# A change to a kernel

A Trainium2 kernel in raw Bass. Each change is traced through the code before it is run; then its result is given, and at the end why.

## The inputs

From the reference program:

~~~python
D_MODEL = 1024
BATCH = 1
SEQ = 256
DEPTH = 2
BRANCH_W = D_MODEL // 2
N_BRANCH = 3
SB_HDIM = 64
SB_HEADS = BRANCH_W // SB_HDIM
SB_QBLOCK = 128
MB_HDIM = 64
MB_HEADS = BRANCH_W // MB_HDIM
MB_BLOCK = 256
MB_TOPK = 3
MB_QCHUNK = 16
ROPE_THETA = 500000.0
ROPE_DIM = MB_HDIM // 4
ML_HEADS = 4
ML_HDIM = BRANCH_W // ML_HEADS
ML_CHUNK = 64
CONV_W = 4
N_GROUPS = 4
EXPERTS_PER_GROUP = 8
N_EXPERTS = N_GROUPS * EXPERTS_PER_GROUP
EXPERT_TOPK = 2
D_EXPERT = D_MODEL // 4
RMS_EPS = 1e-6
P_IN = 10 * BRANCH_W + 2 * ML_HEADS + N_BRANCH * D_MODEL
kernel_name = "hybrid_sb_moba_mlstm_hmoe"
_drawn_inputs = setup_inputs
def setup_inputs(seed: int = 0) -> dict:
    key = jax.random.key(seed)
    ks = jax.random.split(key, 20)
    def nrm(k, shape, scale):
        return jax.random.normal(k, shape, jnp.float32) * scale
    x = nrm(ks[0], (BATCH, SEQ, D_MODEL), 1.0)
    start = jax.random.randint(ks[1], (BATCH,), 0, 4096, dtype=jnp.int32)
    positions = (start[:, None] + jnp.arange(SEQ, dtype=jnp.int32)[None, :]).astype(jnp.int32)
    norm1_g = 1.0 + nrm(ks[2], (DEPTH, D_MODEL), 0.02)
    w_in = nrm(ks[3], (DEPTH, D_MODEL, P_IN), D_MODEL ** -0.5)
    qn_g = 1.0 + nrm(ks[4], (DEPTH, MB_HDIM), 0.02)
    kn_g = 1.0 + nrm(ks[5], (DEPTH, MB_HDIM), 0.02)
    conv_w = nrm(ks[6], (DEPTH, CONV_W, 2 * BRANCH_W), CONV_W ** -0.5)
    i_bias = nrm(ks[7], (DEPTH, ML_HEADS), 0.1)
    f_bias = jnp.linspace(3.0, 6.0, ML_HEADS, dtype=jnp.float32)[None, :] + nrm(ks[8], (DEPTH, ML_HEADS), 0.1)
    ml_gate_b = jnp.concatenate([i_bias, f_bias], axis=-1)
    w_branch = nrm(ks[9], (DEPTH, N_BRANCH, BRANCH_W, D_MODEL), BRANCH_W ** -0.5)
    w_out = nrm(ks[10], (DEPTH, D_MODEL, D_MODEL), D_MODEL ** -0.5)
    norm2_g = 1.0 + nrm(ks[11], (DEPTH, D_MODEL), 0.02)
    w_rg = nrm(ks[12], (DEPTH, D_MODEL, N_GROUPS), D_MODEL ** -0.5)
    b_rg = nrm(ks[13], (DEPTH, N_GROUPS), 0.01)
    w_re = nrm(ks[14], (DEPTH, D_MODEL, N_EXPERTS), D_MODEL ** -0.5)
    b_re = nrm(ks[15], (DEPTH, N_EXPERTS), 0.01)
    w1 = nrm(ks[16], (DEPTH, N_EXPERTS, D_MODEL, D_EXPERT), D_MODEL ** -0.5)
    w3 = nrm(ks[17], (DEPTH, N_EXPERTS, D_MODEL, D_EXPERT), D_MODEL ** -0.5)
    w2 = nrm(ks[18], (DEPTH, N_EXPERTS, D_EXPERT, D_MODEL), D_EXPERT ** -0.5)
    return {"x": x, "positions": positions, "norm1_g": norm1_g, "w_in": w_in,
            "qn_g": qn_g, "kn_g": kn_g, "conv_w": conv_w, "ml_gate_b": ml_gate_b,
            "w_branch": w_branch, "w_out": w_out, "norm2_g": norm2_g,
            "w_rg": w_rg, "b_rg": b_rg, "w_re": w_re, "b_re": b_re,
            "w1": w1, "w3": w3, "w2": w2}
def setup_inputs(seed=0):
    import zlib
    import numpy as np
    out = dict(_drawn_inputs(seed))
    spreads = {}
    factors = {'qn_g': 3.537, 'kn_g': 6.375, 'b_rg': 8.0, 'b_re': 6.714}
    for name, (base, spread) in spreads.items():
        noise = np.random.default_rng([zlib.crc32(name.encode()), seed]).standard_normal(out[name].shape)
        drawn = base * np.exp(spread * noise) if base else spread * noise
        out[name] = jnp.asarray(drawn.astype(out[name].dtype))
    for name, factor in factors.items():
        out[name] = (out[name] * factor).astype(out[name].dtype)
    return out
~~~

## The kernel

This version passes the check below. Parts that the changes do not touch are left out, as marked.

~~~python
from contextlib import ExitStack
import numpy as np
import concourse.bass as bass
from concourse import mybir
ALU = mybir.AluOpType
ACT = mybir.ActivationFunctionType
AX = mybir.AxisListType
F32 = mybir.dt.float32
F32R = mybir.dt.float32r
BF16 = mybir.dt.bfloat16
I32 = mybir.dt.int32
P = 128
SEQ, D = 256, 1024
DEPTH = 2
NT = SEQ // P
NK = D // P
W = D // 2
NC = W // P
HD = 64
HEADS = W // HD
ML_HEADS = 4
# ... lines 22 to 26 left out
NG, NE, FE = 4, 32, D // 4
NR = NG + NE
EPG = NE // NG
CHUNK = 512
COL_IF = 10 * W
COL_GATE = COL_IF + 2 * ML_HEADS
SLOTS = 32
MAX_ROUNDS = SEQ // SLOTS
BATCH = 8
HALF = BATCH // 2
BATCHES = NE // BATCH
PAIRS = NE // 2
# ... lines 39 to 48 stand in the diff
INDEX = {name: i for i, (name, _) in enumerate(CHUNKS)}
BIG = [(n, c) for n, c in CHUNKS if n != "if"]
STREAM = [("in", c) for _, c in BIG] + [("branch", b) for b in range(3)] + [("out", n) for n in range(2)]
PLACE = {n: i for i, (n, _) in enumerate(BIG)}
FIRST_BRANCH, FIRST_OUT = len(BIG), len(BIG) + 3
MIX_UNITS, MIX_PARTS = 2 * len(STREAM), PARTS * len(STREAM)
# ... lines 55 to 60 left out
class Chain:
    def __init__(self, eng, sem):
        self.eng, self.sem, self.n = eng, sem, 0
    def mark(self, ins):
        self.n += 1
        ins.then_inc(self.sem, 1)
        return self.n
    def until(self, n):
        self.eng.wait_ge(self.sem, n)
    def after(self, ins):
        self.until(self.mark(ins))
# ... lines 72 to 80 left out
        engines = (nc.sync, nc.scalar, nc.vector, nc.gpsimd, nc.tensor)
# ... lines 82 to 85 left out
class Region:
    def __init__(self, nc, at, end):
        self.nc, self.at, self.end = nc, at, end
    def sb(self, name, shape, dt=F32):
        tile = self.nc.alloc_sbuf_tensor_at(name, shape, dt, offset=self.at)
        self.at += -(-int(np.prod(shape[1:])) * (2 if dt == BF16 else 4) // 32) * 32
        assert self.at <= self.end, (name, self.at, self.end)
        return tile
    def part(self, size):
        self.at += size
        assert self.at <= self.end, (self.at, self.end)
        return Region(self.nc, self.at - size, self.at)
    def again(self):
        return Region(self.nc, self.at, self.end)
def tensors(nc, ctx):
# ... lines 101 to 104 left out
    end = nc.sbuf_usable_end // 32 * 32
    ctx.enter_context(nc.sbuf_tensor("arena", [P, (end - base) // 4], F32))
    whole = Region(nc, base, end)
    sb = whole.sb
    t.x = sb("x_res", [P, NT, D])
    t.ident, t.trineg, t.tri = (sb(n, [P, P]) for n in ("ident", "trineg", "tri"))
    t.neg_mask, t.ones, t.negones = (sb(n, [P, P]) for n in ("neg_mask", "ones", "negones"))
    t.eps, t.junk = sb("eps", [P, 1]), sb("junk", [P, 1])
    t.fold, t.index, t.index_i = sb("fold", [P, SLOTS]), sb("index", [P, NE]), sb("index_i", [P, NE], I32)
    t.slot_no = sb("slot_no", [P, SLOTS])
    t.in_group, t.in_group_i = sb("index_in_group", [P, NE]), sb("index_in_group_i", [P, NE], I32)
    t.pos_i, t.pos, t.freq = sb("pos_i", [P, NT], I32), sb("pos", [P, NT]), sb("freq", [P, ROT])
# ... lines 117 to 128 stand in the diff
    one = whole.part(36960)
    sb = one.again().sb
# ... lines 131 to 137 left out
    sb = one_b.sb
    units_one = sb("units_over_attention", [P, 4, UNIT])
    t.act1, t.u = sb("silu_h1", [P, 2, SLOTS]), sb("h3_weighted", [P, 2, SLOTS])
    t.lg = sb("logits", [P, NT, NR])
# ... lines 142 to 147 left out
    t.A = sb("assigned", [P, NT, NE], BF16)
    t.most = sb("most_tokens", [P, 2])
# ... lines 150 to 152 left out
    branches = r.sb("branchT_parts", [P, 3, 2, NC, SEQ], F32R)
    t.brT = [branches[:, :, part] for part in range(2)]
    gates_at = r.at
# ... lines 156 to 161 stand in the diff
    once_XT1 = r.again().sb("unit_over_XT1", [P, UNIT])
    XT1 = r.sb("XT1", [P, NK, BATCH * SLOTS])
    t.wif, t.ifT = r.again().sb("w_if", [P, NK, SLOTS]), Region(nc, r.at + 1024, two.end).sb("if_by_feature", [P, SEQ])
    units_gate = r.sb("unit_over_gates", [P, UNIT])
    t.xs = r.again().sb("scaled_x", [P, NT, D])
    once_y = r.again().sb("unit_over_y", [P, UNIT])
    t.yhi, t.ylo = r.sb("y_hi", [P, D], F32R), r.sb("y_lo", [P, D], F32R)
    spare = r.again()
    xn_first.append(r.sb("xn_first_lo", [P, D], F32R))
# ... lines 171 to 177 stand in the diff
    t.ring_a_at = [10, 11, 6, 8]
    three = whole.again()
    sb = three.again().sb
    t.ta, t.tb, t.tw = sb("attn_a", [P, 4, 384]), sb("attn_b", [P, 4, 384]), sb("attn_w", [P, 4, 384])
    t.convw, t.convr = sb("conv_w", [P, 4 * 2 * NC]), sb("conv_rows", [4 * 2 * NC, P])
    sb = spare.sb
# ... lines 184 to 191 left out
    r = three.again()
# ... lines 193 to 200 stand in the diff
    t.ps_a = ctx.enter_context(nc.psum_tensor("ps_a", [P, 4, 512], F32))
# ... lines 202 to 222 left out
    pos_in, sq_done, rs_ready, ach = (ph.sem(n) for n in ("positions_loaded", "sum_sq_done", "rstd_ready", "act_chain"))
# ... lines 224 to 284 left out
    ch, v = chain, nc.vector
# ... lines 286 to 291 left out
    big = float(1.5 * 2 ** 23)
# ... lines 293 to 295 left out
        ch.after(v.scalar_tensor_tensor(out=t.ang[:, :, :], in0=t.turn[:, :, :], scalar=-c,
                                        in1=t.ang[:, :, :], op0=ALU.mult, op1=ALU.add))
    ch.after(v.tensor_scalar(t.turn[:, :, :], t.ang[:, :, :], np.pi / 2, -two_pi, ALU.is_gt, ALU.mult))
    ch.after(v.scalar_tensor_tensor(out=t.turn[:, :, :], in0=t.ang[:, :, :], scalar=np.pi / 2,
                                    in1=t.turn[:, :, :], op0=ALU.add, op1=ALU.add))
# ... lines 301 to 303 left out
def layer(nc, t, d, l):
    ph = Phase(nc, f"l{l}")
    S = ph.sem
    last_layer = l == DEPTH - 1
# ... lines 308 to 320 left out
    hi_ready, lo_ready, part_used = S("high_ready"), S("low_ready"), S("part_used")
# ... lines 322 to 335 left out
    ml_s, ml_p, ml_pt, ml_w, ml_o, ml_e, sig = (S(n) for n in (
        "ml_scores", "ml_probs", "ml_probsT", "ml_probsT_copied", "ml_out", "ml_out_ready", "gates_ready"))
    merged, xm_added, ml_prod = S("merged"), S("x_mixed"), S("ml_product")
# ... lines 339 to 349 stand in the diff
    unit_in = [S(f"unit_in{i}") for i in range(len(t.once) + len(t.ring))]
    unit_used, y_first = S("unit_used"), S("y_first_half")
    sel_ready, selw_ready = S("select_ready"), S("weighted_ready")
    rows_given, rows_act, rows_dve = S("first_rows_given"), S("first_rows_act"), S("first_rows_dve")
# ... lines 354 to 357 left out
    esq_done, esum_ready, next_rs = S("next_sum_sq"), S("next_sum_sq_both"), S("next_rstd")
# ... lines 359 to 361 left out
    of_a_round = [unit_used, y_first, sel_ready, selw_ready, rows_given, rows_act, rows_dve, first_given, first_taken,
                  given, taken, h_copied, silu_h, hid_ready, yhi_done, ylo_done, s_done, s_last, x_added, round_over,
# ... lines 364 to 370 stand in the diff
    order, used, steps = [], [], []
# ... lines 372 to 387 left out
    def use_bank(p):
        nonlocal banks, gathers
        n = p // HALF
        i = gathers - n * len(STEPS)
        if n + 1 < BATCHES and i < len(STEPS):
            steps.append(("gather", (n + 1, i, banks)))
            banks += 1
            gathers += 1
    for p in range(PAIRS):
# ... lines 397 to 399 left out
        else:
            use_bank(p)
            outputs(p - 1)
# ... lines 403 to 432 stand in the diff
        @block.sync
        def _(sp):
            def after_branch(b):
                sp.wait_ge(part_used, PARTS * (FIRST_BRANCH + b + 1))
            def split_last(u):
                sp.wait_ge(lo_ready, 2 * (u + 1))
# ... lines 439 to 479 stand in the diff
                    for src, dst in [
# ... lines 481 to 485 left out
                        sp.dma_start(dst, src).then_inc(smalls, 16)
# ... lines 487 to 489 left out
                if u == MIX_RING + 16:
                    sp.dma_start(t.g2T[:, :], d.norm2_g[l].rearrange("(k p) -> p k", p=P),
                                 allow_slow_non_contiguous=True).then_inc(router_in, 16)
                    for src, dst in [
# ... lines 494 to 498 left out
                        sp.dma_start(dst, src).then_inc(router_in, 16)
                sp.wait_ge(lo_ready, 2 * (u - MIX_RING + 1))
                mixer_unit(sp, t, d, l, u, slot_in[u % MIX_RING])
                units_ahead(u)
# ... lines 503 to 511 stand in the diff
                        sp.sem_clear(s)
# ... lines 513 to 516 left out
            if not last_layer:
                load_gain1(sp, t, d, l + 1)
                for u in range(MIX_RING):
                    sp.wait_ge(unit_used, max(c for n, c in enumerate(used) if place_of(n) == ONCE + t.ring_a_at[u]))
# ... lines 521 to 529 left out
        def _(pool):
# ... lines 531 to 541 left out
        def _(pe):
# ... lines 543 to 549 left out
            def part(i):
                pe.wait_ge(hi_ready, i + 1)
                pe.wait_ge(lo_ready, i + 1)
                return mix_buf(whi, i), mix_buf(wlo, i)
# ... lines 554 to 691 left out
            def ml_out():
                pe.wait_ge(ml_w, 1)
                pe.wait_ge(proj_copied, INDEX["mlv"] + 1)
                for c in range(NC):
                    mm(psA[:, c, 0:256], mlv[:, 0, c * P:(c + 1) * P], tw[:, c, 0:256], start=True, stop=False,
                       skip_group_check=True)
# ... lines 698 to 709 left out
            def branch(b, halves=(0, 1)):
                pe.wait_ge(*((sb_e, 2), (mb_e, 2), (ml_e, 1))[b])
                for half in halves:
                    pair = take_pair()
# ... lines 714 to 721 stand in the diff
            project("if")
# ... lines 723 to 729 left out
            pair = take_pair()
            for q in range(PARTS):
# ... lines 732 to 758 stand in the diff
                    for tt in range(NT):
                        o = (k % 2) * SEQ + tt * P
# ... lines 761 to 781 stand in the diff
            mm(counts[:, NE:2 * NE], t.ones_bf[:, :], t.A[:, 0, :], start=False, stop=True,
               skip_group_check=True).then_inc(counted, 1)
# ... lines 784 to 789 stand in the diff
                        last = mm(dst, part[tt][:, k * P:(k + 1) * P], t.sel[:, tt, :, 0, :],
                                  start=tt == 0 and part is t.xn_hi, stop=tt == NT - 1 and part is t.xn_lo)
                return last
# ... lines 793 to 797 left out
            def select_T(bank, q):
                for j in range(2):
                    for tt in range(NT):
                        o = j * SEQ + tt * P
                        e = 2 * (2 * q + j)
# ... lines 803 to 821 stand in the diff
                    arrived(pe, n + w)
                    unit = unit_buf(n + w).rearrange("p (k n) -> p k n", k=NK)
                    for i in range(2):
                        for c in range(TILES):
                            ins = mm(ps_h[c * SLOTS:(c + 1) * SLOTS, w * FE:(w + 1) * FE], xT[:, 2 * c + i, slots],
                                     unit[:, 2 * c + i, :], start=w == 0 and i == 0, stop=i == 1,
                                     skip_group_check=True)
                            if i == 1:
                                ins.then_inc(unit_used, 1)
# ... lines 831 to 846 left out
            with pe.Fori(0, rounds) as r:
# ... lines 848 to 902 left out
                with pe.If(r + 1 < rounds):
                    pe.wait_ge(s_last, 4)
                    pe.sem_inc(round_over, 1)
# ... lines 906 to 911 stand in the diff
            A = nc.scalar.activation
            splits = [0]
            def split(count):
                for _ in range(count):
# ... lines 916 to 924 left out
                    if i >= SPLITS:
                        act.wait_ge(part_used, i - SPLITS + 1)
                    A(mix_buf(whi, i), mix_raw(i), ACT.Copy).then_inc(hi_ready, 1)
            def x_high(b):
                act.wait_ge(t.gain_in, 16 * (l + 1))
                act.wait_ge(xT_done, b + 1)
                for k in (2 * b, 2 * b + 1):
                    A(aT[0][:, k, :], psA[:, b, (k % 2) * SEQ:(k % 2 + 1) * SEQ], ACT.Copy,
                      scale=t.gain1[:, k:k + 1]).then_inc(xhi, 1)
# ... lines 934 to 1039 left out
            A(brT[0][:, 2], tb[:, :, 0:256], ACT.Copy).then_inc(out_hi, 1)
            split(2); sigmoid(NC + 2 * NK, NC + 3 * NK, "g5")
            nc.scalar.preload_act_table_set(EXP_LN)
            for half in range(2):
                split(2)
                act.wait_ge(merged, 5 + half)
                A(aT[0][:, 4 * half:4 * half + 4, :], gates[:, NC + 4 * half:NC + 4 * half + 4, :],
                  ACT.Copy).then_inc(merged_hi, 1)
            split(8)
            def rstd(tt, summed, done):
                act.wait_ge(summed, tt + 1)
# ... lines 1051 to 1092 stand in the diff
                        ins.then_inc(rows_act, 1)
            first_rows()
            act.wait_ge(rounds_ready, 1)
            rounds = act.value_load(t.rounds[0:1, 0:1], min_val=1, max_val=MAX_ROUNDS)
            with act.Fori(0, rounds) as r:
                for what, arg in steps:
                    if what == "hidden":
                        e, n = arg
                        act.wait_ge(unit_used, used[n + 1])
                        if e:
                            act.wait_ge(given, h_used[e - 1])
                        A(t.h[:, :], ps_h, ACT.Copy).then_inc(h_copied, 1)
                    elif what == "first":
                        kind, q = STEPS[arg]
                        bank = psP[:, arg - NK, :]
# ... lines 1108 to 1115 stand in the diff
                        kind, k = STEPS[i]
                        buf = n % 2
# ... lines 1118 to 1126 left out
                    elif what == "hT":
# ... lines 1128 to 1130 left out
                            act.wait_ge(hid_ready, e)
                        A(t.act1[:, :, :], ps_x[:, 0:2 * SLOTS].rearrange("p (j s) -> p j s", j=2),
# ... lines 1133 to 1140 stand in the diff
                                act.wait_ge(s_done, 2 * (p - 1) + n2 + 1)
                            A(t.yhi[:, n2 * 512:(n2 + 1) * 512], ps_y[:, n2, :], ACT.Copy).then_inc(yhi_done, 1)
                with act.If(r + 1 < rounds):
                    act.wait_ge(x_added, 4)
                    act.sem_inc(round_over, 1)
                    act.wait_ge(go_act, 1)
# ... lines 1147 to 1156 stand in the diff
        def _(dve):
# ... lines 1158 to 1160 left out
            def split(count):
                for _ in range(count):
# ... lines 1163 to 1167 left out
                    v.tensor_tensor(mix_buf(wlo, i), mix_raw(i), mix_buf(whi, i).bitcast(F32),
                                    ALU.subtract).then_inc(lo_ready, 1)
# ... lines 1170 to 1296 left out
            def merge(b, half):
# ... lines 1298 to 1304 left out
                ins = v.tensor_tensor(gb, ps, gb, ALU.mult)
                if b:
                    ch.after(ins)
                    ins = v.tensor_tensor(g0, g0, gb, ALU.add)
# ... lines 1309 to 1326 left out
            v.tensor_tensor(tb[:, :, 0:256], psA[:, :, 0:256], gates[:, 0:NC, :], ALU.mult).then_inc(ml_prod, 1)
            dve.wait_ge(out_hi, 5)
            v.tensor_tensor(brT[1][:, 2], tb[:, :, 0:256], brT[0][:, 2].bitcast(F32), ALU.subtract).then_inc(ml_e, 1)
            split(2); merge(1, 1)
            for half in range(2):
# ... lines 1332 to 1334 left out
                v.tensor_tensor(aT[1][:, o, :], gates[:, NC + 4 * half:NC + 4 * half + 4, :],
                                aT[0][:, o, :].bitcast(F32), ALU.subtract).then_inc(merged_lo, 1)
            split(8)
# ... lines 1338 to 1376 stand in the diff
            place_in_group = bc(t.in_group[:, :], 1, NT)
            n = ch.mark(v.tensor_reduce(t.m1[:, :, :], rest, AX.X, ALU.max))
# ... lines 1379 to 1400 left out
            v.tensor_tensor(t.gexp[:, :, :], groups, bc(t.gmax[:, :], 2, NG), ALU.subtract).then_inc(gexp_in, 1)
# ... lines 1402 to 1404 left out
            v.tensor_tensor(t.er[:, :, :], t.m2[:, :, :], t.m1[:, :, :], ALU.subtract).then_inc(er_in, 1)
            ch.until(n)
            ch.after(v.scalar_tensor_tensor(out=t.key[:, :, :], in0=t.key[:, :, :], scalar=-64.0,
                                               in1=place_in_group, op0=ALU.mult, op1=ALU.add))
            ch.after(v.tensor_reduce(t.kmin[:, :, :], key, AX.X, ALU.min))
# ... lines 1410 to 1419 stand in the diff
                "p (t e) -> p t e", t=NT), scalar=1.0, in1=t.A[:, :, :], op0=ALU.add, op1=ALU.mult))
            def select(n, again):
                ex = slice(n * BATCH, (n + 1) * BATCH)
                for tt in range(NT):
                    v.tensor_tensor(t.sel[:, tt, :, again, :], bc(t.slot_no[:, :], 1, BATCH),
                                    bc(t.place[:, tt, ex], 2, SLOTS), ALU.is_equal).then_inc(sel_ready, 1)
            def weigh(n, chain):
                ex = slice(n * BATCH, (n + 1) * BATCH)
                dve.wait_ge(sel_ready, 2 * NT * (n + 1))
                for tt in range(NT):
                    v.tensor_tensor(t.selw[:, tt], t.sel[:, tt, :, 0, :].bitcast(F32), bc(t.comb[:, tt, ex], 2, SLOTS),
# ... lines 1431 to 1442 stand in the diff
            ch.after(v.tensor_scalar(t.w1[:, :, :], t.er[:, :, :], 1.0, None, ALU.add))
# ... lines 1444 to 1461 stand in the diff
            with dve.Fori(0, rounds) as r:
                for what, arg in steps:
# ... lines 1464 to 1468 left out
                    elif what == "gather" and arg[1] == len(STEPS) - 1 and arg[0] < BATCHES - 1:
                        n, _, uses = arg
# ... lines 1471 to 1550 left out
~~~

## The check

Each version is built for the chip and then run in the instruction-level simulator with its race detector on. The run must end, and the outputs must be finite and agree with the reference within bounds. A version can fail by a data race, a semaphore race, a deadlock, NaN or inf, wrong values, a read of memory that it has not written, or a refusal by the build. The simulator fills memory that was never written with NaN and refuses most reads of bytes that still belong to an earlier tile.

## Change 1, to the kernel above

~~~diff
--- before.py
+++ after.py
@@ -39,10 +39,11 @@
 UNIT = 2048
 PART = UNIT // 2
 SPLITS = 6
+ONCE_UNITS = (4, 5, 9)
 MIX_RING = 4
 PARTS = 4
 TILES = P // SLOTS
-EXP_LN = "natural_log_exp_and_others"
+EXP_LN, SILU = "natural_log_exp_and_others", "silu_and_others"
 CHUNKS = [("sbq", 0), ("sbk", W), ("sbv", 2 * W), ("if", COL_IF), ("mlq", 6 * W), ("mlk", 7 * W),
           ("mbq", 3 * W), ("mbk", 4 * W), ("mlv", 8 * W), ("mbv", 5 * W), ("mlo", 9 * W)]
 CHUNKS += [(f"g{i}", COL_GATE + i * CHUNK) for i in range(3 * D // CHUNK)]
@@ -117,12 +118,13 @@
     t.ang, t.turn, t.sin, t.cos = (sb(n, [P, NT, ROT]) for n in ("ang", "turn", "sin", "cos"))
     t.gain1, t.g2T, t.g2K = sb("gain1", [P, NK]), sb("gain2_by_feature", [P, NK]), sb("gain2_by_weight_row", [P, NK])
     t.rs = sb("rstd", [P, NT])
-    t.sq = sb("sum_sq", [P, NT, 2])
+    t.sq = sb("sum_sq", [P, NT, 3])
     t.msum = sb("sum_sq_both", [P, NT])
     t.wr, t.br = sb("w_router", [P, NK, NR]), sb("b_router", [P, NR])
     t.tri_bf, t.ones_bf = sb("tri_strict_bf", [P, P], BF16), sb("ones_bf", [P, P], BF16)
     t.comb, t.place = sb("combine", [P, NT, NE]), sb("place", [P, NT, NE])
     t.rounds = sb("rounds", [1, 1], I32)
+    whole.part(-whole.at % 64)
     t.ring_a = sb("weight_ring", [P, MIX_RING, UNIT])
     split_buffers = whole.again()
     t.whi, t.wlo = (sb(f"w_{n}", [P, SPLITS, PART], F32R) for n in ("high", "low"))
@@ -156,6 +158,7 @@
     t.gates = r.sb("gates", [P, NC + 3 * NK, SEQ])
     r = two.again()
     xn_second = [r.sb(f"xn_second_{n}", [P, D], F32R) for n in ("hi", "lo")]
+    once_selT = r.again().sb("unit_over_selectT", [P, UNIT])
     t.selT = [r.sb(f"selectT{i}", [P, HALF, SEQ], F32R) for i in range(2)]
     units_branch = r.sb("units_over_branches", [P, 3, UNIT])
     xn_first = [r.sb("xn_first_hi", [P, D], F32R)]
@@ -171,7 +174,7 @@
     t.xn_hi, t.xn_lo = ([first, second] for first, second in zip(xn_first, xn_second))
     units_split = split_buffers.sb("units_over_splits", [P, 6, UNIT])
     one_, split_ = ([b[:, i, :] for i in range(n)] for b, n in ((units_one, 4), (units_split, 6)))
-    t.once = [once_XT1[:, :], once_y[:, :]]
+    t.once = [once_y[:, :], once_XT1[:, :], once_selT[:, :]]
     t.ring = [one_[0], one_[2], one_[1], one_[3], units_branch[:, 0, :], units_branch[:, 1, :], t.ring_a[:, 2, :],
               units_gate[:, :], t.ring_a[:, 3, :], units_branch[:, 2, :], t.ring_a[:, 0, :], t.ring_a[:, 1, :]]
     t.ring += [split_[i] for i in (0, 3, 1, 4, 2, 5)]
@@ -193,8 +196,9 @@
     sb = r.sb
     t.xT = three.again().sb("xT_router", [P, NK, SEQ])
     t.XT = [sb("XT0", [P, NK, BATCH * SLOTS]), XT1]
+    sel_at = r.at
     t.sel, t.selw = sb("select", [P, NT, BATCH, 2, SLOTS], F32R), sb("select_weighted", [P, NT, BATCH, SLOTS])
-    t.xg = r.again().sb("x_grouped", [P, D])
+    t.xg = [Region(nc, at, three.end).sb(f"x_grouped_{n}", [P, D]) for n, at in (("first", sel_at), ("second", r.at))]
     t.cw = [sb(f"slot_weight{i}", [P, BATCH * SLOTS]) for i in range(2)]
     t.h = sb("h", [P, 2 * FE])
     t.hid = [sb(f"hid{i}", [P, 2, 2, SLOTS]) for i in range(2)]
@@ -339,11 +343,13 @@
     ang_ready, trig_ready = S("angles_ready"), S("trig_ready")
     dch, ach = S("dve_chain"), S("act_chain")
     router_in, wr_ready = S("router_loads"), S("router_scaled")
-    out_first, if_T, xg_ready = S("out_first_tile"), S("if_T_copied"), S("x_grouped")
+    out_first, if_T = S("out_first_tile"), S("if_T_copied")
+    xg_ready = [S("x_grouped_first"), S("x_grouped_second")]
     x_tr, xT_first, xT_second = S("x_transposed"), S("xT_first_half"), S("xT_second_half")
     sq_done, msum_ready, rs_ready = S("sum_sq_done"), S("sum_sq_both"), S("rstd_ready")
     most_counted = S("most_counted")
     xn_hi_done, xn_lo_done = S("xn_hi_done"), S("xn_lo_done")
+    out_third, xT_third, xT_last = S("out_third_quarter"), S("xT_third_quarter"), S("xT_last_quarter")
     logits_done, gexp_in, gexp_done, er_in, er_done, picked, counted, rounds_ready = (S(n) for n in (
         "logits_done", "group_exp_in", "group_exp_done", "ratio_in", "ratio_done", "picked", "counted",
         "rounds_ready"))
@@ -364,7 +370,7 @@
                   round_chain, again_chain, *unit_in]
     psP, psA = t.ps_a, t.ps_b
     ps_h, ps_x, ps_y = t.ps_b[:, 0, :], t.ps_b[:, 1, :], t.ps_b[:, 2:4, :]
-    logits = [psP[:, 2, 64 * tt:64 * tt + NR] for tt in range(NT)]
+    logits = [psA[:, tt, 0:NR] for tt in range(NT)]
     counts = psP[:, 3, :]
     SMALLS = 8
     ROUTER = 6
@@ -403,30 +409,35 @@
             use_bank(p)
         hidden_T(2 * p)
         hidden(2 * p + 1)
+        if p == 1:
+            steps.append(("first_selT", 0))
         if p:
             use_bank(p)
             steps.append(("scatter", p - 1))
         hidden_T(2 * p + 1)
-        use_bank(p)
+        if p:
+            use_bank(p)
     outputs(PAIRS - 1)
     steps.append(("scatter", PAIRS - 1))
     ONCE, RING = len(t.once), len(t.ring)
     PLACES = ONCE + RING
+    ring_units = [n for n in range(len(order)) if n not in ONCE_UNITS]
+    turn = {n: i for i, n in enumerate(ring_units)}
     y_used = [used[n] for what, arg in steps if what == "y" for n in arg[1:]]
     def mix_raw(i):
         return t.ring_a[:, i // 2 % MIX_RING, i % 2 * PART:(i % 2 + 1) * PART].rearrange("p (k n) -> p k n", k=2)
     def mix_buf(w, i):
         return w[:, i % SPLITS, :].rearrange("p (k n) -> p k n", k=2)
     def place_of(n):
-        return n if n < ONCE else ONCE + (n - ONCE) % RING
+        return ONCE_UNITS.index(n) if n in ONCE_UNITS else ONCE + turn[n] % RING
     def unit_buf(n):
-        return t.once[n] if n < ONCE else t.ring[(n - ONCE) % RING]
+        return t.once[ONCE_UNITS.index(n)] if n in ONCE_UNITS else t.ring[turn[n] % RING]
     def load_unit(sp, n):
         kind, e = order[n]
         src = {"w1": d.w1, "w3": d.w3, "w2": d.w2}[kind][l, e].rearrange("(p k) n -> p (k n)", p=P)
         sp.dma_start(unit_buf(n), src).then_inc(unit_in[place_of(n)], 16)
     def arrived(eng, n):
-        eng.wait_ge(unit_in[place_of(n)], 16 * (1 if n < ONCE else (n - ONCE) // RING + 1))
+        eng.wait_ge(unit_in[place_of(n)], 16 * (1 if n in ONCE_UNITS else turn[n] // RING + 1))
     def first_bank(k):
         return psP[:, k // 2, k % 2 * 256:(k % 2 + 1) * 256]
     with nc.Block(no_gpsimd_drain=True) as block:
@@ -439,41 +450,43 @@
             def units_ahead(u):
                 if u == 33:
                     sp.wait_ge(mb_t, 1)
-                    load_unit(sp, 2)
+                    load_unit(sp, 0)
                 elif u == 35:
                     sp.wait_ge(mb_s, 2)
-                    load_unit(sp, 3)
+                    load_unit(sp, 1)
                 elif u == 37:
                     sp.wait_ge(mb_o, 2)
                     sp.wait_ge(d_ready, 1)
-                    load_unit(sp, 4)
+                    load_unit(sp, 2)
                 elif u == 38:
                     sp.wait_ge(ml_s, 1)
-                    load_unit(sp, 5)
+                    load_unit(sp, 3)
                     after_branch(0)
-                    load_unit(sp, 6)
+                    load_unit(sp, 4)
                 elif u == MIX_UNITS - 1:
                     after_branch(1)
-                    load_unit(sp, 7)
+                    load_unit(sp, ring_units[5])
                     split_last(38)
-                    load_unit(sp, 8)
+                    load_unit(sp, ring_units[6])
                     sp.wait_ge(merged, 4)
-                    load_unit(sp, 9)
+                    load_unit(sp, ring_units[7])
                     split_last(39)
-                    load_unit(sp, 10)
+                    load_unit(sp, ring_units[8])
                     after_branch(2)
-                    load_unit(sp, 11)
+                    load_unit(sp, ring_units[9])
                     sp.wait_ge(merged, 6)
-                    load_unit(sp, 1)
+                    load_unit(sp, ONCE_UNITS[0])
                     split_last(40)
-                    load_unit(sp, 12)
+                    load_unit(sp, ring_units[10])
                     sp.wait_ge(merged_lo, 2)
-                    load_unit(sp, 0)
+                    load_unit(sp, ONCE_UNITS[1])
                     split_last(41)
-                    load_unit(sp, 13)
-                    for n in range(14, PLACES):
-                        sp.wait_ge(part_used, MIX_PARTS - SPLITS + 2 * ((n - 14) // 2 + 1))
-                        load_unit(sp, n)
+                    load_unit(sp, ring_units[11])
+                    for i in range(12, RING):
+                        sp.wait_ge(part_used, MIX_PARTS - SPLITS + 2 * ((i - 12) // 2 + 1))
+                        if i == RING - 2:
+                            load_unit(sp, ONCE_UNITS[2])
+                        load_unit(sp, ring_units[i])
             for u in range(MIX_RING, MIX_UNITS):
                 if u == MIX_RING + 2:
                     sp.wait_ge(wif_zeroed, 1)
@@ -503,9 +516,9 @@
             sp.wait_ge(rounds_ready, 1)
             rounds = sp.value_load(t.rounds[0:1, 0:1], min_val=1, max_val=MAX_ROUNDS)
             with sp.Fori(0, rounds) as r:
-                for n in range(PLACES, len(order)):
-                    sp.wait_ge(unit_used, used[n - RING])
-                    load_unit(sp, n)
+                for i in range(RING, len(ring_units)):
+                    sp.wait_ge(unit_used, used[ring_units[i - RING]])
+                    load_unit(sp, ring_units[i])
                 with sp.If(r + 1 < rounds):
                     sp.wait_ge(round_over, 3)
                     for s in of_a_round:
@@ -714,8 +727,7 @@
                     for q in range(2):
                         by_feature(PARTS * (FIRST_BRANCH + b) + 2 * half + q, pair, [x[:, b] for x in brT], q, NC)
             def router(k, tt):
-                return mm(logits[tt], t.xT[:, k, tt * P:(tt + 1) * P], t.wr[:, k, :], start=k == 0 and tt == 0,
-                          stop=k == NK - 1, skip_group_check=True)
+                return mm(logits[tt], t.xT[:, k, tt * P:(tt + 1) * P], t.wr[:, k, :], start=k == 0, stop=k == NK - 1)
             project("sbq"); project("sbk"); project("sbv")
             pe.wait_ge(smalls, 16 * SMALLS)
             tr(psA[:, 0, 0:32], convr[:, :], t.ident[0:32, 0:32]).then_inc(cw_t, 1)
@@ -732,27 +744,30 @@
                 pe.wait_ge(merged_lo, q // 2 + 1)
                 by_token(PARTS * FIRST_OUT + q, pair, aT, q)
             pair = take_pair()
-            def out_tile(tt, q):
+            def out_part(dst, tt, q, cols):
                 hi, lo = part(PARTS * (FIRST_OUT + 1) + q)
                 for k in range(2):
                     row = 2 * q + k
                     xh, xl = (x[:, row, tt * P:(tt + 1) * P] for x in aT)
-                    mm(pair[:, tt, :], xh, hi[:, k, :], start=row == 0, stop=False)
-                    mm(pair[:, tt, :], xh, lo[:, k, :], start=False, stop=False)
-                    last = mm(pair[:, tt, :], xl, hi[:, k, :], start=False, stop=row == NK - 1)
+                    mm(dst, xh, hi[:, k, cols], start=row == 0, stop=False)
+                    mm(dst, xh, lo[:, k, cols], start=False, stop=False)
+                    last = mm(dst, xl, hi[:, k, cols], start=False, stop=row == NK - 1)
                 return last
-            def second_half(tt):
-                pe.wait_ge(xm_added, tt + 2)
-                for k in range(4, NK):
-                    last = tr(psA[:, 2 + tt, (k - 4) * P:(k - 3) * P], t.x[:, tt, k * P:(k + 1) * P], t.ident[:, :])
+            def out_tile(q):
+                return out_part(pair[:, 0, :], 0, q, slice(0, CHUNK))
+            def third_quarter(q):
+                return out_part(pair[:, 1, 0:256], 1, q, slice(0, 256))
+            def last_quarter(q):
+                return out_part(psP[:, 3, 0:256], 1, q, slice(256, CHUNK))
+            def transposed(dst, tt, first, count):
+                for k in range(first, first + count):
+                    last = tr(dst[:, (k - first) * P:(k - first + 1) * P], t.x[:, tt, k * P:(k + 1) * P], t.ident[:, :])
                 last.then_inc(x_tr, 1)
-            def logits_second(tt):
-                pe.wait_ge(xT_second, tt + 1)
-                for k in range(4, NK):
-                    last = router(k, tt)
-                last.then_inc(logits_done, 1)
+            def idle_work(count):
+                for _ in range(count):
+                    mm(ps_y[:, 0, 0:P], t.ident[:, :], t.ones[:, :], start=True, stop=True)
             for q in range(2):
-                out_tile(0, q)
+                out_tile(q)
             pe.wait_ge(xm_added, 1)
             for b in range(2):
                 for k in (2 * b, 2 * b + 1):
@@ -761,21 +776,39 @@
                         last = tr(psA[:, b, o:o + P], t.x[:, tt, k * P:(k + 1) * P], t.ident[:, :])
                 last.then_inc(x_tr, 1)
             for q in range(2, PARTS):
-                last = out_tile(0, q)
+                last = out_tile(q)
             last.then_inc(out_first, 1)
-            out_tile(1, 0).then_inc(part_used, 1)
+            third_quarter(0)
+            last_quarter(0).then_inc(part_used, 1)
             pe.wait_ge(xT_first, 2)
             pe.wait_ge(wr_ready, 1)
             for tt in range(NT):
                 for k in range(4):
                     router(k, tt)
-            out_tile(1, 1).then_inc(part_used, 1)
-            second_half(0)
-            for q in range(2, PARTS):
-                out_tile(1, q).then_inc(part_used, 1)
-            logits_second(0)
-            second_half(1)
-            logits_second(1)
+            third_quarter(1)
+            last_quarter(1).then_inc(part_used, 1)
+            pe.wait_ge(xm_added, 2)
+            transposed(psA[:, 2, :], 0, 4, 4)
+            third_quarter(2)
+            last_quarter(2).then_inc(part_used, 1)
+            pe.wait_ge(xT_second, 1)
+            for k in range(4, NK):
+                last = router(k, 0)
+            last.then_inc(logits_done, 1)
+            third_quarter(3).then_inc(out_third, 1)
+            last_quarter(3).then_inc(part_used, 1)
+            pe.wait_ge(xm_added, 3)
+            transposed(psA[:, 3, :], 1, 4, 2)
+            pe.wait_ge(xm_added, 4)
+            transposed(psA[:, 2, :], 1, 6, 2)
+            pe.wait_ge(xT_third, 1)
+            for k in (4, 5):
+                router(k, 1)
+            pe.wait_ge(xT_last, 1)
+            for k in (6, 7):
+                last = router(k, 1)
+            last.then_inc(logits_done, 1)
+            idle_work(12)
             pe.wait_ge(picked, 1)
             mm(counts[:, 0:2 * NE], t.tri_bf[:, :], t.A[:, :, :].rearrange("p t e -> p (t e)"), start=True, stop=True,
                skip_group_check=True)
@@ -784,6 +817,7 @@
             for tt in range(NT):
                 last = mm(ps_x[:, 0:NE], t.ones_bf[:, :], t.A[:, tt, :], start=tt == 0, stop=tt == NT - 1)
             last.then_inc(most_counted, 1)
+            idle_work(2)
             def rows(dst, k):
                 for tt in range(NT):
                     for part in (t.xn_hi, t.xn_lo):
@@ -803,19 +837,25 @@
                         last = tr(bank[:, o:o + P], t.sel[:, tt, e:e + 2].rearrange("p e d s -> p (e d s)").bitcast(F32), t.ident[:, :])
                 return last
             def first_rows():
-                pe.wait_ge(xn_hi_done, NT)
-                pe.wait_ge(xn_lo_done, NT)
-                pe.wait_ge(sel_ready, NT)
-                for k in range(NK):
-                    last = rows(first_bank(k), k)
-                    if k % 2:
-                        last.then_inc(rows_given, 1)
+                for tt in range(NT):
+                    pe.wait_ge(sel_ready, tt + 1)
+                    pe.wait_ge(xn_hi_done, tt + 1)
+                    for k in range(NK):
+                        features = slice(k * P, (k + 1) * P)
+                        mm(first_bank(k), t.xn_hi[tt][:, features], t.sel[:, tt, :, 0, :], start=tt == 0 and k % 2 == 0,
+                           stop=False, skip_group_check=True)
+                        if k == 0:
+                            pe.wait_ge(xn_lo_done, tt + 1)
+                        last = mm(first_bank(k), t.xn_lo[tt][:, features], t.sel[:, tt, :, 0, :], start=False,
+                                  stop=tt == NT - 1, skip_group_check=True)
+                        if tt == NT - 1 and k % 2:
+                            last.then_inc(rows_given, 1)
             def hidden(e, n):
                 if e:
                     pe.wait_ge(h_copied, e)
                 else:
-                    pe.wait_ge(rows_act, 2)
-                    pe.wait_ge(rows_dve, 2)
+                    pe.wait_ge(rows_act, 3)
+                    pe.wait_ge(rows_dve, 1)
                 slots = slice(e % BATCH * SLOTS, (e % BATCH + 1) * SLOTS)
                 xT = t.XT[e // BATCH % 2]
                 for w in range(2):
@@ -906,6 +946,8 @@
                     pe.wait_ge(go_pe, 1)
                     pe.sem_clear(go_pe)
                     first_rows()
+            if not last_layer:
+                idle_work(24)
         @block.scalar
         def _(act):
             ch = Chain(act, ach)
@@ -1051,42 +1093,48 @@
                 r = t.rs[:, tt:tt + 1]
                 ch.after(A(r, t.msum[:, tt:tt + 1], ACT.Ln, bias=t.eps[:, :], scale=1.0 / D))
                 A(r, r, ACT.Exp, scale=-0.5).then_inc(done, 1)
-            def square(tt, n, done):
-                if n or tt:
-                    act.wait_ge(done, 2 * n + tt)
-                A(t.selw[:, :, :, :].rearrange("p t e s -> p (t e s)"), t.x[:, tt, n * CHUNK:(n + 1) * CHUNK], ACT.Square,
-                  accum_out=t.sq[:, tt, n:n + 1]).then_inc(done, 1)
+            def square(tt, cols, i, done, before):
+                if before:
+                    act.wait_ge(done, before)
+                A(t.selw[:, :, :, :].rearrange("p t e s -> p (t e s)")[:, 0:cols.stop - cols.start], t.x[:, tt, cols],
+                  ACT.Square, accum_out=t.sq[:, tt, i:i + 1]).then_inc(done, 1)
+            halves = [slice(n * CHUNK, (n + 1) * CHUNK) for n in range(2)]
             def grouped(b):
                 return b.rearrange("p (k q) -> p k q", k=NK)
             act.wait_ge(merged_lo, 2)
             act.wait_ge(xm_added, 1)
             for tt in range(NT):
-                square(tt, 0, sq_done)
+                square(tt, halves[0], 0, sq_done, tt)
             for b in range(2):
                 act.wait_ge(x_tr, b + 1)
                 A(t.xT[:, 2 * b:2 * b + 2, :], psA[:, b, :].rearrange("p (k n) -> p k n", k=2),
                   ACT.Copy).then_inc(xT_first, 1)
-            A(grouped(t.xg[:, :])[:, :, 0:P // 2], t.x[:, 1, 0:CHUNK].rearrange("p (q k) -> p k q", k=NK),
-              ACT.Copy).then_inc(xg_ready, 1)
+            A(grouped(t.xg[1][:, :])[:, :, 0:P // 2], t.x[:, 1, 0:CHUNK].rearrange("p (q k) -> p k q", k=NK),
+              ACT.Copy).then_inc(xg_ready[1], 1)
+            def x_normalised(tt, parts):
+                act.wait_ge(rs_ready, tt + 1)
+                act.wait_ge(xg_ready[tt], parts)
+                A(t.xn_hi[tt][:, :], t.xg[tt][:, :], ACT.Copy, scale=t.rs[:, tt:tt + 1]).then_inc(xn_hi_done, 1)
             act.wait_ge(xm_added, 2)
-            square(0, 1, sq_done)
+            square(0, halves[1], 1, sq_done, 2)
             rstd(0, msum_ready, rs_ready)
-            act.wait_ge(rs_ready, 1)
-            A(grouped(t.xn_hi[0][:, :]), t.x[:, 0, :].rearrange("p (q k) -> p k q", k=NK), ACT.Copy,
-              scale=t.rs[:, 0:1]).then_inc(xn_hi_done, 1)
+            x_normalised(0, 2)
             act.wait_ge(xm_added, 3)
-            square(1, 1, sq_done)
+            square(1, slice(CHUNK, CHUNK + 256), 1, sq_done, 3)
+            act.wait_ge(x_tr, 4)
+            A(t.xT[:, 4:6, P:], psA[:, 3, 0:256].rearrange("p (k n) -> p k n", k=2), ACT.Copy).then_inc(xT_third, 1)
+            act.wait_ge(xm_added, 4)
+            square(1, slice(CHUNK + 256, D), 2, sq_done, 4)
             rstd(1, msum_ready, rs_ready)
-            act.wait_ge(rs_ready, 2)
-            act.wait_ge(xg_ready, 2)
-            A(t.xn_hi[1][:, :], t.xg[:, :], ACT.Copy, scale=t.rs[:, 1:2]).then_inc(xn_hi_done, 1)
+            x_normalised(1, 3)
             act.wait_ge(gexp_in, 1)
             A(t.gexp[:, :, :], t.gexp[:, :, :], ACT.Exp).then_inc(gexp_done, 1)
             act.wait_ge(er_in, 1)
             A(t.er[:, :, :], t.er[:, :, :], ACT.Exp).then_inc(er_done, 1)
+            nc.scalar.preload_act_table_set(SILU)
             act.wait_ge(router_in, 16 * ROUTER)
             def first_rows():
-                for k in (0, 1, 4, 5):
+                for k in range(6):
                     act.wait_ge(rows_given, k // 2 + 1)
                     ins = A(t.XT[0][:, k, :], first_bank(k), ACT.Copy, scale=t.g2K[:, k:k + 1])
                     if k % 2:
@@ -1108,8 +1156,9 @@
                         act.wait_ge(first_given, arg - NK + 1)
                         if kind == "weights":
                             A(t.cw[0][:, :], bank[:, 0:256], ACT.Copy).then_inc(first_taken, 1)
-                        else:
-                            A(t.selT[0][:, 2 * q:2 * q + 2, :], bank.rearrange("p (q n) -> p q n", n=SEQ),
+                    elif what == "first_selT":
+                        for q in range(2):
+                            A(t.selT[0][:, 2 * q:2 * q + 2, :], psP[:, 1 + q, :].rearrange("p (q n) -> p q n", n=SEQ),
                               ACT.Copy).then_inc(first_taken, 1)
                     elif what == "gather":
                         n, i, uses = arg
@@ -1133,8 +1182,6 @@
                           ACT.Silu).then_inc(silu_h, 1)
                     elif what == "y":
                         p, n = arg
-                        if p == PAIRS - 1:
-                            nc.scalar.preload_act_table_set(EXP_LN)
                         for n2 in range(2):
                             act.wait_ge(*((y_first, TILES * (p + 1)), (unit_used, used[n]))[n2])
                             if p:
@@ -1147,10 +1194,11 @@
                     act.sem_clear(go_act)
                     first_rows()
             if not last_layer:
+                nc.scalar.preload_act_table_set(EXP_LN)
                 for n in range(2):
                     for tt in range(NT):
                         act.wait_ge(x_added, 2 * n + tt + 1)
-                        square(tt, n, esq_done)
+                        square(tt, halves[n], n, esq_done, 2 * n + tt)
                 for tt in range(NT):
                     rstd(tt, esum_ready, next_rs)
         @block.vector
@@ -1338,39 +1386,47 @@
             out = [psP[:, 2 * (i % 2):2 * (i % 2) + 2, :] for i in (len(CHUNKS) + 6, len(CHUNKS) + 7)]
             dve.wait_ge(part_used, PARTS * (FIRST_OUT + 1))
             v.tensor_tensor(t.x[:, :, 0:CHUNK], out[0], t.x[:, :, 0:CHUNK], ALU.add).then_inc(xm_added, 1)
-            dve.wait_ge(out_first, 1)
-            dve.wait_ge(xm_added, 1)
-            def add_second(tt):
-                v.tensor_tensor(t.x[:, tt, CHUNK:], out[1][:, tt, :], t.x[:, tt, CHUNK:], ALU.add).then_inc(xm_added, 1)
+            def group_x(tt, cols, added):
+                dve.wait_ge(xm_added, added)
+                v.tensor_copy(t.xg[tt][:, :].rearrange("p (k q) -> p k q", k=NK)[:, :, cols.start // NK:cols.stop // NK],
+                              t.x[:, tt, cols].rearrange("p (q k) -> p k q", k=NK)).then_inc(xg_ready[tt], 1)
+            def add_out(tt, ps, cols):
+                v.tensor_tensor(t.x[:, tt, cols], ps, t.x[:, tt, cols], ALU.add).then_inc(xm_added, 1)
             def sum_squares(tt, squared, count, done):
                 dve.wait_ge(squared, count)
                 v.tensor_tensor(t.msum[:, tt:tt + 1], t.sq[:, tt, 0:1], t.sq[:, tt, 1:2], ALU.add).then_inc(done, 1)
-            def copy_xT(tt):
-                dve.wait_ge(x_tr, tt + 3)
-                v.tensor_copy(t.xT[:, 4:, tt * P:(tt + 1) * P],
-                              psA[:, 2 + tt, :].rearrange("p (k n) -> p k n", k=4)).then_inc(xT_second, 1)
-            def grouped(b):
-                return b.rearrange("p (k q) -> p k q", k=NK)
-            add_second(0)
+            def low(tt):
+                dve.wait_ge(xn_hi_done, tt + 1)
+                v.scalar_tensor_tensor(out=t.xn_lo[tt][:, :], in0=t.xg[tt][:, :], scalar=t.rs[:, tt:tt + 1],
+                                       in1=t.xn_hi[tt][:, :].bitcast(F32), op0=ALU.mult,
+                                       op1=ALU.subtract).then_inc(xn_lo_done, 1)
+            def logits_out(tt):
+                dve.wait_ge(logits_done, tt + 1)
+                dve.wait_ge(rs_ready, tt + 1)
+                return ch.mark(v.scalar_tensor_tensor(out=t.lg[:, tt, :], in0=logits[tt], scalar=t.rs[:, tt:tt + 1],
+                                                      in1=t.br[:, :], op0=ALU.mult, op1=ALU.add))
+            third, last = slice(CHUNK, CHUNK + 256), slice(CHUNK + 256, D)
+            group_x(0, slice(0, CHUNK), 1)
+            dve.wait_ge(out_first, 1)
+            add_out(0, out[1][:, 0, :], slice(CHUNK, D))
+            group_x(0, slice(CHUNK, D), 2)
             sum_squares(0, sq_done, 3, msum_ready)
-            copy_xT(0)
-            dve.wait_ge(xn_hi_done, 1)
-            v.scalar_tensor_tensor(out=grouped(t.xn_lo[0][:, :]), in0=t.x[:, 0, :].rearrange("p (q k) -> p k q", k=NK),
-                                   scalar=t.rs[:, 0:1], in1=grouped(t.xn_hi[0][:, :].bitcast(F32)), op0=ALU.mult,
-                                   op1=ALU.subtract).then_inc(xn_lo_done, 1)
+            low(0)
+            dve.wait_ge(x_tr, 3)
+            v.tensor_copy(t.xT[:, 4:, 0:P], psA[:, 2, :].rearrange("p (k n) -> p k n", k=4)).then_inc(xT_second, 1)
+            dve.wait_ge(out_third, 1)
+            add_out(1, out[1][:, 1, 0:256], third)
+            group_x(1, third, 3)
             dve.wait_ge(part_used, MIX_PARTS)
-            add_second(1)
-            dve.wait_ge(xm_added, 3)
-            v.tensor_copy(grouped(t.xg[:, :])[:, :, P // 2:],
-                          t.x[:, 1, CHUNK:].rearrange("p (q k) -> p k q", k=NK)).then_inc(xg_ready, 1)
-            copy_xT(1)
-            sum_squares(1, sq_done, 4, msum_ready)
-            dve.wait_ge(logits_done, 2)
-            dve.wait_ge(rs_ready, 2)
-            for tt in range(NT):
-                n = ch.mark(v.scalar_tensor_tensor(out=t.lg[:, tt, :], in0=logits[tt], scalar=t.rs[:, tt:tt + 1],
-                                                   in1=t.br[:, :], op0=ALU.mult, op1=ALU.add))
-            ch.until(n)
+            add_out(1, psP[:, 3, 0:256], last)
+            group_x(1, last, 4)
+            logits_out(0)
+            dve.wait_ge(x_tr, 5)
+            v.tensor_copy(t.xT[:, 6:, P:], psA[:, 2, 0:256].rearrange("p (k n) -> p k n", k=2)).then_inc(xT_last, 1)
+            dve.wait_ge(sq_done, 5)
+            v.scalar_tensor_tensor(out=t.msum[:, 1:2], in0=t.sq[:, 1, 0:1], scalar=t.sq[:, 1, 1:2], in1=t.sq[:, 1, 2:3],
+                                   op0=ALU.add, op1=ALU.add).then_inc(msum_ready, 1)
+            ch.until(logits_out(1))
             four = "p t (g e) -> p t g e"
             groups, rest = t.lg[:, :, 0:NG], t.lg[:, :, NG:].rearrange(four, g=NG)
             em, key, oh1, oh2, A = (b[:, :, :].rearrange(four, g=NG) for b in (t.em, t.key, t.oh1, t.oh2, t.A))
@@ -1410,10 +1466,6 @@
             ch.after(v.tensor_tensor(oh2, key, bc(t.kmin[:, :, :], 3, EPG), ALU.is_equal))
             ch.after(v.tensor_tensor(A, oh1, oh2, ALU.add))
             v.tensor_tensor(A, A, bc(t.ohg[:, :, :], 3, EPG), ALU.mult).then_inc(picked, 1)
-            dve.wait_ge(xn_hi_done, 2)
-            v.scalar_tensor_tensor(out=t.xn_lo[1][:, :], in0=t.xg[:, :], scalar=t.rs[:, 1:2],
-                                   in1=t.xn_hi[1][:, :].bitcast(F32), op0=ALU.mult,
-                                   op1=ALU.subtract).then_inc(xn_lo_done, 1)
             dve.wait_ge(picked, 1)
             dve.wait_ge(counted, 1)
             ch.after(v.scalar_tensor_tensor(out=t.place[:, :, :], in0=counts[:, 0:2 * NE].rearrange(
@@ -1431,12 +1483,19 @@
                                     ALU.mult).then_inc(selw_ready, 1)
                 chain.after(v.tensor_scalar(t.place[:, :, ex], t.place[:, :, ex], -float(SLOTS), None, ALU.add))
             def first_rows():
-                for k in (2, 3, 6, 7):
+                for k in (6, 7):
                     dve.wait_ge(rows_given, k // 2 + 1)
                     ins = v.tensor_scalar(t.XT[0][:, k, :], first_bank(k), t.g2K[:, k:k + 1], None, ALU.mult)
                     if k % 2:
                         ins.then_inc(rows_dve, 1)
             select(0, 0)
+            low(1)
+            big = float(1.5 * 2 ** 23)
+            dve.wait_ge(most_counted, 1)
+            ch.after(v.tensor_reduce(t.most[:, 0:1], ps_x[:, 0:NE], AX.X, ALU.max))
+            ch.after(v.tensor_scalar(t.most[:, 1:2], t.most[:, 0:1], SLOTS / 2 - 0.5, 1.0 / SLOTS, ALU.add, ALU.mult))
+            ch.after(v.tensor_scalar(t.most[:, 1:2], t.most[:, 1:2], big, -big, ALU.add, ALU.add))
+            v.tensor_copy(t.rounds[:, :], t.most[0:1, 1:2]).then_inc(rounds_ready, 1)
             dve.wait_ge(gexp_done, 1)
             ch.after(v.tensor_reduce(t.gsum[:, :], t.gexp[:, :, :], AX.X, ALU.add))
             dve.wait_ge(er_done, 1)
@@ -1444,18 +1503,12 @@
             ch.after(v.tensor_tensor(t.w1[:, :, :], t.w1[:, :, :], bc(t.gsum[:, :], 2, NG), ALU.mult))
             ch.after(v.reciprocal(t.w1[:, :, :], t.w1[:, :, :]))
             ch.after(v.tensor_tensor(t.w1[:, :, :], t.w1[:, :, :], t.ohg[:, :, :], ALU.mult))
+            first_rows()
             ch.after(v.tensor_tensor(t.w2[:, :, :], t.w1[:, :, :], t.er[:, :, :], ALU.mult))
             v.tensor_tensor(oh1, oh1, bc(t.w1[:, :, :], 3, EPG), ALU.mult)
             ch.after(v.tensor_tensor(oh2, oh2, bc(t.w2[:, :, :], 3, EPG), ALU.mult))
             ch.after(v.tensor_tensor(t.comb[:, :, :], t.oh1[:, :, :], t.oh2[:, :, :], ALU.add))
-            big = float(1.5 * 2 ** 23)
-            dve.wait_ge(most_counted, 1)
-            ch.after(v.tensor_reduce(t.most[:, 0:1], ps_x[:, 0:NE], AX.X, ALU.max))
-            ch.after(v.tensor_scalar(t.most[:, 1:2], t.most[:, 0:1], SLOTS / 2 - 0.5, 1.0 / SLOTS, ALU.add, ALU.mult))
-            ch.after(v.tensor_scalar(t.most[:, 1:2], t.most[:, 1:2], big, -big, ALU.add, ALU.add))
-            v.tensor_copy(t.rounds[:, :], t.most[0:1, 1:2]).then_inc(rounds_ready, 1)
             select(0, 1)
-            first_rows()
             weigh(0, ch)
             rounds = dve.value_load(t.rounds[0:1, 0:1], min_val=1, max_val=MAX_ROUNDS)
             rch = Chain(dve, round_chain)
~~~

### Trace

1. Hunks in the diff's order:
 - Constants: `ONCE_UNITS = (4, 5, 9)`, `SILU`.
 - SBUF: `sum_sq` gets 3 columns, `ring_a` is aligned to 64, `once_selT` is new over `selT`, `t.once` becomes y, XT1, selT, and `xg` becomes two tiles.
 - Semaphores: `xg_ready` becomes two, and `out_third`, `xT_third`, `xT_last` are new.
 - `logits` moves to `psA` banks 0 and 1.
 - Steps: `first_selT` at p == 1, and the last `use_bank` is dropped at p == 0.
 - Unit placement: `ring_units`, `turn`, `place_of`, `unit_buf`, `arrived`.
 - SP: `units_ahead` is renumbered and the ring refill goes by ring index.
 - PE: the second token tile is cut into quarters (`psP` banks 1 and 3), with a new transpose order, `idle_work`, and `first_rows` by token tile.
 - ACT: squares in three parts, `x_normalised`, six of the first rows, table preloads moved.
 - DVE: `group_x`, `add_out`, `low`, `logits_out`, rounds computed earlier.

2. Sizes. `sum_sq` goes from 16 to 24 bytes, both padded to 32. `sel` is 2*8*2*32*4 = 4096 bytes, as large as `x_grouped_first`. `selw` is 2048 bytes and is used as square scratch outside it. `once_selT` is 8192 bytes, exactly the two 4096-byte `selT` tiles. The alignment costs under 64 bytes.

3. Steps. `first_selT` follows hidden(3). Each `hidden` takes units n and n+1, and outputs(0) takes two, so hidden(2) has 4 and 5, and hidden(3) has 8 and 9. Unit 9 is read before ACT writes `selT[0]`, because ACT's "hidden" step waits `used[n + 1]`. Are there enough gather steps for batch 1? Lines 401 and 403 are both in the `else`, so p = 1..3 give 4 calls each, 12. The `arg - NK` banks 0 to 2 imply 11 steps, so 12 suffices.

4. Ring map. `ring_units` = 0, 1, 2, 3, 6, 7, 8, 10, 11, ... Thus turn[6] = 4, turn[7] = 5, turn[8] = 6, turn[10] = 7. With RING = 18, unit 6 belongs in `t.ring[4]` = `units_branch[:, 0, :]`, with semaphore `unit_in[3 + 4]`.

5. SP loads, run by hand.
 - u = 33: unit 0, ring 0.
 - u = 35: unit 1, ring 1.
 - u = 37: unit 2, ring 2.
 - u = 38: unit 3, ring 3; then `after_branch(0)` and `load_unit(sp, 4)`.
 - u = 41: `ring_units[5]` to `ring_units[11]`, with ONCE_UNITS[0] = 4 and ONCE_UNITS[1] = 5 between.
 - The tail: `ring_units[12..17]` and unit 9.
 Does `load_unit(sp, 4)` mean ring index 4? `unit_buf(4)` tests `n in ONCE_UNITS`, which is true, and returns `t.once[0]` = `once_y`. So unit 4 is loaded twice and unit 6 (`ring_units[4]`) not at all. The old line was `load_unit(sp, 6)`, which was `t.ring[4]` under the old map, matching the `after_branch(0)` wait that protects `units_branch[:, 0, :]`.

6. What does the early load overwrite? `gates` is 28*256*4 = 28672 bytes. The overlays XT1 (8192), the gate unit (8192) and y (8192) after `xn_first_hi` (4096) add up to 28672 too. The start of `xn_first_hi` rests on sizes: `xn_second` 8192, `selT` 8192, `units_branch` 24576, the last equal to `branches`. On that layout y covers gate rows 20 to 27, NC + 2*NK to NC + 3*NK, the gates of branch 2. The code agrees: the proper load of `ONCE_UNITS[0]` stands behind `sp.wait_ge(merged, 6)`, the last merge.

7. Does anything order the early one? SP has waited `part_used` for 4*(FIRST_BRANCH + 1) parts, and `ml_s` 1. Those cover branch 0's matmuls only. Still to come are ACT's `sigmoid(NC + 2 * NK, NC + 3 * NK, "g5")`, and DVE's merges of branch 2, which do `v.tensor_tensor(gb, ps, gb, ALU.mult)` in place. No printed line makes either wait for `unit_in[0]`, nor the DMA for `merged` at 6. Two writers of the same bytes, a DMA and an engine, are therefore unordered. In time the 8 KiB-per-partition transfer also falls where these gates are live.

8. The missing unit, followed on. PE in outputs(0) calls for unit 6: `arrived` waits `unit_in[7]` for 16. The next load of that place is ring index 22, and SP waits there for `used[ring_units[4]]` = `used[6]`, which needs PE to use unit 6. That is a cycle in the first round of layer 0, so a hang is certain if execution gets so far. In addition `unit_in[0]` reaches 32, so PE's wait at 16 is met by the wrong copy.

9. PSUM in the new tail. The second pair, i = 24, is `psP` banks 0 and 1; i = 23 is banks 2 and 3. `last_quarter(0)` writes bank 3 after `xm_added` 1, which is DVE's read of banks 2 and 3. DVE reads bank 1 after `out_third` while PE writes bank 3. `transposed(psA[:, 2, :], 1, 6, 2)` comes after `xT_second` 1. `router` starts in `psA` banks 0 and 1 after `xT_first` 2. No two engines meet in a bank here.

10. `first_rows`: bank 0 holds k = 0 and 1. The start is on tt == 0, k even; k = 1 finds its bits clear and overwrites, then accumulates, which is the first of the two idioms that the Trainium skill's PSUM page gives. ACT marks k = 1, 3, 5, hence `rows_act` 3, and DVE marks k = 7, hence `rows_dve` 1. Both match `hidden`.

11. Counts: `sq_done` waits 1, 2, 3, 4 on ACT and 3, 5 on DVE, five increments. `x_tr` has 2 + 3 = 5. `xg_ready[1]` has one from ACT and two from DVE, waited at 3. `part_used` still gets four in this tile. DVE's `first_rows` follows `select(0, 0)` and `low(1)`, all that PE needs, so no cycle arises there.

12. `idle_work` writes `psA` bank 2 after `xT_last` 1. The last 24 follow the final scatter, whose operands are the copies of `ps_y`; its waits are left out. The handling of `first_selT` on PE and DVE is left out as well.

13. Weighing: `load_unit(sp, 4)` in the u == 38 arm causes both faults. The stray DMA into live gates comes during layer 0's mixer, unordered on every schedule, well before PE can stall on unit 6 in the expert loop. The race detector should therefore report the overlap on `once_y` and `gates` first, with the deadlock as runner-up.

Verdict before the run: it fails with a data race (chance of passing: 2 in 100).

### Result

The version failed with a data race.

~~~text
RaceCondition: Single-core race (core 0)
READ(gates_119) without proper synchronization with prior op WRITE(unit_over_y_133) that updates l0_unit_in0 to 16, but this READ only waited on l0_unit_in0 >= 0. The prior op is SDMA packets on HWDGE queue of SP (qSPDynamicHW) engines 0,1,2,3,4,5,6,7,8,9,10,11,12,13,14,15 (#61 on engine 0).
Prior Instruction I-380 :  SP DMACopy wait:S[l0_part_used]>=68 out=[dt.float32@unit_over_y_133_set:[[2048, 128], [1, 2048]]] in=[dt.float32@in_w1_dram_set+524288:[[2048, 128], [1, 2048]]] queue=qSPDynamicHW mode=Copy oob_is_err=True cce_op=AluOpType.bypass single_packet=False ant_dge_precooked=True  update:S[l0_unit_in0]+=16
Current Instruction I-4788 : ACT Activation wait:S[l0_proj_copied]>=17 out=[dt.float32@gates_119_set+5120:[[7168, 128], [1, 2048]]] in=[dt.float32@gates_119_set+5120:[[7168, 128], [1, 2048]], 0, 1, 0] func=ActivationFunctionType.Sigmoid  update:S[l0_gates_ready]++1
~~~

## Trying a fix

Steps 5 to 7 found this fault. The prior write, I-380 with `part_used` at 68, is the stray `load_unit(sp, 4)` into `unit_over_y`, raising `unit_in[0]` to 16. The read, I-4788, is ACT's in-place sigmoid from `gates` element 5120, row 20. The place needs ring index 4, unit 6.

~~~diff
--- before.py
+++ after.py
@@ -463,5 +463,5 @@
                     load_unit(sp, 3)
                     after_branch(0)
-                    load_unit(sp, 4)
+                    load_unit(sp, ring_units[4])
                 elif u == MIX_UNITS - 1:
                     after_branch(1)
~~~

Unit 6 now goes to `units_branch[:, 0, :]`, which `after_branch(0)` frees, and raises `unit_in[7]`, so PE's wait in the expert loop and SP's later wait on `used[6]` can be met. Unit 4 is loaded once, behind `merged` at 6. The loads then cover units 0 to 20 once each. No space or semaphore is added. The remaining risk is a second fault in the left-out handling of `first_selT` or of the reload between rounds. Chance of passing: 90 in 100.

The patched version passed the check.

The run confirms that the one line was what failed the check. The patch cures the fault and adds no wait; it keeps the whole change and gives up no overlap. The other literal calls, `load_unit(sp, 0)` to `load_unit(sp, 3)`, name the right units and need no mending. The simulator pass met the risk that the forecast left in the left-out handling of `first_selT`; the reload between rounds runs only if `rounds` is above 1, which nothing shown tells; the patched version was not run on a chip.

## Why change 1 failed

The deciding rule comes from the message: a read of bytes that a DMA writes must be ordered with that DMA, either after it, for instance by a wait on its semaphore, or before it, with the DMA itself held back until the read is done. Before the change the latter held: this arm's `load_unit(sp, 6)` filled `t.ring[4]`, and the load over y stood behind `sp.wait_ge(merged, 6)`. A chip would meet the fault too: nothing holds the DMA back until the last merge, so it can overwrite live gates with expert weights. The Trainium skill's DMA page says that a DMA's data is known to have landed only at the full count of its semaphore, and no printed line of ACT or DVE waits for that count. Unit 6 never arrives either (not run).

The trace in hindsight. The forecast was right. Steps 5 to 7 decided it: the double load of unit 4, the overlay on gate rows 20 to 27, and the missing wait. The message confirms the early load and its overlap with those rows; the second load of unit 4 is read from the code. One phrase in step 7 is false: "Those cover branch 0's matmuls only". `part_used` at 68 is 64 projection parts plus 4 of branch 0; the conclusion stands. Step 6's placement rested partly on sizes with lines left out; the message does not print the exact start of `once_y`. Step 8's hang was not run; it follows from the code, of which PE's `outputs` is left out here, and the patched version lacks it because unit 6 is loaded. Step 12's remark on the final scatter's operands rests on left-out lines. On those, and on `first_selT` on PE and DVE, there is only the patched version's pass in the simulator.

To carry over. When a change turns a contiguous numbering of buffers into an index list, rewrite every literal argument by hand through the new map, checking both the buffer it now selects and the wait that guards it, and that each unit is loaded exactly once per round.
